# Splitting the last output-projection tile into two 256-column parts, with its norm, residual and store reworked

A Trainium2 kernel in raw Bass, reviewed for correctness before it was run.

## The reference

~~~python
import jax, jax.numpy as jnp
from jax import lax
import numpy as np
D_MODEL = 1024
BATCH = 1
SEQ = 512
DEPTH = 1
DEC_BATCH = 8
DEC_SEQ = 4
PAST_LEN = 1024
PAGE_SIZE = 128
MIX_WIDTH = D_MODEL
N_HEADS = 8
HEAD_DIM = 64
N_KV_HEADS = 4
KV_GROUP = N_HEADS // N_KV_HEADS
ATT_WIDTH = N_HEADS * HEAD_DIM
KV_WIDTH = N_KV_HEADS * HEAD_DIM
MOBA_BLOCK = 256
MOBA_TOP_K = 3
Q_BLOCK = 32
GM_WIDTH = MIX_WIDTH - ATT_WIDTH
GM_GROUPS = 8
GM_GROUP_DIM = GM_WIDTH // GM_GROUPS
GM_CHUNK = 128
IN_COLS = ATT_WIDTH + 2 * KV_WIDTH + ATT_WIDTH + 3 * GM_WIDTH
NORM_EPS = 1e-6
LN_EPS = 1e-5
kernel_name = "hymba_moba_gmlp_decoder_step"
def rms_norm(x, g):
    xf = x.astype(jnp.float32)
    y = xf * lax.rsqrt(jnp.mean(xf * xf, axis=-1, keepdims=True) + NORM_EPS)
    return (y * g.astype(jnp.float32)).astype(x.dtype)
def group_layer_norm(v, g):
    shp = v.shape
    vf = v.astype(jnp.float32).reshape(shp[:-1] + (GM_GROUPS, GM_GROUP_DIM))
    mu = jnp.mean(vf, axis=-1, keepdims=True)
    var = jnp.mean(jnp.square(vf - mu), axis=-1, keepdims=True)
    y = ((vf - mu) * lax.rsqrt(var + LN_EPS)).reshape(shp)
    return (y * g.astype(jnp.float32)).astype(v.dtype)
def to_blocks(k):
    B, L = k.shape[:2]
    lp = -(-L // MOBA_BLOCK) * MOBA_BLOCK
    k = jnp.pad(k, ((0, 0), (0, lp - L), (0, 0), (0, 0)))
    return k.reshape(B, lp // MOBA_BLOCK, MOBA_BLOCK, N_KV_HEADS, HEAD_DIM).transpose(0, 3, 1, 2, 4)
def moba_queries(q, qpos, kb, vb, kmean, k_own, v_own, own_blk):
    B, KVH, G, Q, D = q.shape
    nb = kb.shape[2]
    n_sel = min(MOBA_TOP_K, nb)
    scale = D ** -0.5
    gate = jnp.einsum('bkgqd,bknd->bkgqn', q, kmean).astype(jnp.float32)
    gate = jnp.where(jnp.arange(nb) < own_blk, gate, -jnp.inf)
    _, idx = lax.top_k(gate, n_sel)
    valid = idx < own_blk
    b_ix = jnp.arange(B)[:, None, None, None, None]
    h_ix = jnp.arange(KVH)[None, :, None, None, None]
    k_sel = kb[b_ix, h_ix, idx]
    v_sel = vb[b_ix, h_ix, idx]
    s_sel = jnp.einsum('bkgqd,bkgqmnd->bkgqmn', q, k_sel).astype(jnp.float32) * scale
    s_sel = jnp.where(valid[..., None], s_sel, -jnp.inf).reshape(B, KVH, G, Q, n_sel * MOBA_BLOCK)
    s_own = jnp.einsum('bkgqd,bknd->bkgqn', q, k_own).astype(jnp.float32) * scale
    kpos = own_blk * MOBA_BLOCK + jnp.arange(MOBA_BLOCK)
    s_own = jnp.where(kpos[None, :] <= qpos[:, None], s_own, -jnp.inf)
    p = jax.nn.softmax(jnp.concatenate([s_sel, s_own], axis=-1), axis=-1)
    p_sel = p[..., :n_sel * MOBA_BLOCK].reshape(B, KVH, G, Q, n_sel, MOBA_BLOCK).astype(vb.dtype)
    p_own = p[..., n_sel * MOBA_BLOCK:].astype(vb.dtype)
    return (jnp.einsum('bkgqmn,bkgqmnd->bkgqd', p_sel, v_sel)
            + jnp.einsum('bkgqn,bknd->bkgqd', p_own, v_own))
def moba_prompt(q, k, v):
    B, S = q.shape[:2]
    kb, vb = to_blocks(k), to_blocks(v)
    kmean = jnp.mean(kb.astype(jnp.float32), axis=3)
    qh = q.reshape(B, S, N_KV_HEADS, KV_GROUP, HEAD_DIM).transpose(0, 2, 3, 1, 4)
    nq = S // Q_BLOCK
    qc = jnp.moveaxis(qh.reshape(B, N_KV_HEADS, KV_GROUP, nq, Q_BLOCK, HEAD_DIM), 3, 0)
    def step(args):
        qi, c = args
        start = c * Q_BLOCK
        qpos = start + jnp.arange(Q_BLOCK)
        own = start // MOBA_BLOCK
        k_own = lax.dynamic_index_in_dim(kb, own, axis=2, keepdims=False)
        v_own = lax.dynamic_index_in_dim(vb, own, axis=2, keepdims=False)
        return moba_queries(qi, qpos, kb, vb, kmean, k_own, v_own, own)
    out = lax.map(step, (qc, jnp.arange(nq, dtype=jnp.int32)))
    return out.transpose(1, 0, 4, 2, 3, 5).reshape(B, S, ATT_WIDTH)
def moba_sample(q, k_new, v_new, k_past, v_past):
    B, T = q.shape[:2]
    past_len = k_past.shape[1]
    kb = to_blocks(jnp.concatenate([k_past, k_new], axis=1))
    vb = to_blocks(jnp.concatenate([v_past, v_new], axis=1))
    kmean = jnp.mean(kb.astype(jnp.float32), axis=3)
    qh = q.reshape(B, T, N_KV_HEADS, KV_GROUP, HEAD_DIM).transpose(0, 2, 3, 1, 4)
    pos = past_len + jnp.arange(T)
    def one(qi, p):
        own = p // MOBA_BLOCK
        k_own = lax.dynamic_index_in_dim(kb, own, axis=2, keepdims=False)
        v_own = lax.dynamic_index_in_dim(vb, own, axis=2, keepdims=False)
        return moba_queries(qi[:, :, :, None], p[None], kb, vb, kmean, k_own, v_own, own)[:, :, :, 0]
    out = jax.vmap(one, in_axes=(3, 0), out_axes=3)(qh, pos)
    return out.transpose(0, 3, 1, 2, 4).reshape(B, T, ATT_WIDTH)
def gmlp_branch(u_raw, v_raw, g_sgu, w_sp, b_sp):
    B, L, _ = v_raw.shape
    u = jax.nn.gelu(u_raw)
    v = group_layer_norm(jax.nn.gelu(v_raw), g_sgu)
    lp = -(-L // GM_CHUNK) * GM_CHUNK
    up = jnp.pad(u, ((0, 0), (0, lp - L), (0, 0)))
    vp = jnp.pad(v, ((0, 0), (0, lp - L), (0, 0)))
    vc = vp.reshape(B, lp // GM_CHUNK, GM_CHUNK, GM_GROUPS, GM_GROUP_DIM)
    w = jnp.where(jnp.tril(jnp.ones((GM_CHUNK, GM_CHUNK), dtype=bool)), w_sp, 0)
    mixed = jnp.einsum('gts,bcsgd->bctgd', w, vc) + b_sp.T[:, :, None]
    out = up * mixed.reshape(B, lp, GM_WIDTH)
    return out[:, :L], v
def hybrid_layer(x, attend, g_pre, w_in, g_sgu, w_sp, b_sp, w_out, g_post):
    B, L, _ = x.shape
    h = rms_norm(x, g_pre)
    z = h @ w_in
    o1 = ATT_WIDTH
    o2 = o1 + KV_WIDTH
    o3 = o2 + KV_WIDTH
    o4 = o3 + ATT_WIDTH
    o5 = o4 + GM_WIDTH
    o6 = o5 + GM_WIDTH
    q, k, v, ga, u, vs, gg = jnp.split(z, [o1, o2, o3, o4, o5, o6], axis=-1)
    q = q.reshape(B, L, N_HEADS, HEAD_DIM)
    k = k.reshape(B, L, N_KV_HEADS, HEAD_DIM)
    v = v.reshape(B, L, N_KV_HEADS, HEAD_DIM)
    att = attend(q, k, v)
    gm, v_rows = gmlp_branch(u, vs, g_sgu, w_sp, b_sp)
    mix = jnp.concatenate([att * jax.nn.silu(ga), gm * jax.nn.silu(gg)], axis=-1)
    y = x + rms_norm(mix @ w_out, g_post)
    return y, k, v, v_rows
def setup_inputs(seed: int = 0) -> dict:
    key = jax.random.key(seed)
    ks = jax.random.split(key, 14)
    n_pages = PAST_LEN // PAGE_SIZE
    n_used = DEC_BATCH * n_pages
    n_phys = n_used + max(1, n_used // 4)
    nrm = jax.random.normal
    page_table = jax.random.permutation(ks[4], n_phys)[:n_used].reshape(DEC_BATCH, n_pages).astype(jnp.int32)
    return {
        "x_prompt": nrm(ks[0], (BATCH, SEQ, D_MODEL), jnp.float32),
        "x_sample": nrm(ks[1], (DEC_BATCH, DEC_SEQ, D_MODEL), jnp.float32),
        "cache_k": nrm(ks[2], (DEPTH, n_phys, PAGE_SIZE, N_KV_HEADS, HEAD_DIM), jnp.float32),
        "cache_v": nrm(ks[3], (DEPTH, n_phys, PAGE_SIZE, N_KV_HEADS, HEAD_DIM), jnp.float32),
        "page_table": page_table,
        "g_pre": 1.0 + 0.05 * nrm(ks[5], (DEPTH, D_MODEL), jnp.float32),
        "w_in": nrm(ks[6], (DEPTH, D_MODEL, IN_COLS), jnp.float32) * D_MODEL ** -0.5,
        "g_sgu": 1.0 + 0.05 * nrm(ks[7], (DEPTH, GM_WIDTH), jnp.float32),
        "w_spatial": nrm(ks[8], (DEPTH, GM_GROUPS, GM_CHUNK, GM_CHUNK), jnp.float32) * GM_CHUNK ** -0.5,
        "b_spatial": 1.0 + 0.1 * nrm(ks[9], (DEPTH, GM_GROUPS, GM_CHUNK), jnp.float32),
        "w_out": nrm(ks[10], (DEPTH, MIX_WIDTH, D_MODEL), jnp.float32) * MIX_WIDTH ** -0.5,
        "g_post": 1.0 + 0.05 * nrm(ks[11], (DEPTH, D_MODEL), jnp.float32),
    }
def reference(x_prompt, x_sample, cache_k, cache_v, page_table, g_pre, w_in, g_sgu,
              w_spatial, b_spatial, w_out, g_post):
    db, n_pages = page_table.shape
    past_len = n_pages * cache_k.shape[2]
    yp, ys = x_prompt, x_sample
    kp_l, vp_l, ks_l, vs_l, sv_l = [], [], [], [], []
    for l in range(DEPTH):
        yp, kp, vp, _ = hybrid_layer(yp, moba_prompt, g_pre[l], w_in[l], g_sgu[l],
                                     w_spatial[l], b_spatial[l], w_out[l], g_post[l])
        k_past = cache_k[l][page_table].reshape(db, past_len, N_KV_HEADS, HEAD_DIM)
        v_past = cache_v[l][page_table].reshape(db, past_len, N_KV_HEADS, HEAD_DIM)
        def attend_sample(q, k, v, k_past=k_past, v_past=v_past):
            return moba_sample(q, k, v, k_past, v_past)
        ys, kn, vn, sv = hybrid_layer(ys, attend_sample, g_pre[l], w_in[l], g_sgu[l],
                                      w_spatial[l], b_spatial[l], w_out[l], g_post[l])
        kp_l.append(kp)
        vp_l.append(vp)
        ks_l.append(kn)
        vs_l.append(vn)
        sv_l.append(sv)
    new_k_prompt = jnp.stack(kp_l)
    new_v_prompt = jnp.stack(vp_l)
    new_k_sample = jnp.stack(ks_l)
    new_v_sample = jnp.stack(vs_l)
    new_sgu_v_sample = jnp.stack(sv_l)
    return (yp, ys, new_k_prompt, new_v_prompt, new_k_sample, new_v_sample, new_sgu_v_sample)
_drawn_inputs = setup_inputs
def setup_inputs(seed=0):
    import zlib
    import numpy as np
    out = dict(_drawn_inputs(seed))
    spreads = {}
    factors = {}
    for name, (base, spread) in spreads.items():
        noise = np.random.default_rng([zlib.crc32(name.encode()), seed]).standard_normal(out[name].shape)
        drawn = base * np.exp(spread * noise) if base else spread * noise
        out[name] = __import__('jax').numpy.asarray(drawn.astype(out[name].dtype))
    for name, factor in factors.items():
        out[name] = (out[name] * factor).astype(out[name].dtype)
    return out
~~~

## The kernel before

This version passed the check below.

Parts that the change does not touch are left out, as marked.

~~~python
from contextlib import ExitStack
import concourse.bass as bass
from concourse import mybir
fp32 = mybir.dt.float32
f32r = mybir.dt.float32r
bf16 = mybir.dt.bfloat16
i32 = mybir.dt.int32
ALU = mybir.AluOpType
ACT = mybir.ActivationFunctionType
AX = mybir.AxisListType
P = 128
D = 1024
KD = D // P
SEQ, DEC_B, DEC_T = 512, 8, 4
SMP = DEC_B * DEC_T
TOK = SEQ + SMP
HALVES = [slice(0, SEQ // 2), slice(SEQ // 2, TOK)]
WIDE = TOK - SEQ // 2
MIX_COLS = [slice(0, SEQ // 2), slice(SEQ // 2, SEQ)]
HEADS, KVH, HD = 8, 4, 64
KVW = KVH * HD
PAGE, PAGES = 128, 8
BLOCK = 256
NBLK = PAGE * PAGES // BLOCK
GRP, GCH = 8, 64
NEG = -1.0e30
RMS_EPS, LN_EPS = 1e-6, 1e-5
QSCALE = HD ** -0.5
Q_T, K_T, V_T, GA_T, U_T, VS_T, GG_T = 0, 4, 6, 8, 12, 16, 20
ORDER = ([("q", j, Q_T + j) for j in range(4)] + [("k", j, K_T + j) for j in range(2)]
# ... lines 31 to 33 left out
NT = len(ORDER)
TILE_OF = {(kind, j): n for n, (kind, j, _) in enumerate(ORDER)}
OUT_CHUNKS = [(hf, kp) for hf in range(2) for kp in range(4)]
NW = NT + len(OUT_CHUNKS)
TT = 5
ROWS = [P] * 4 + [SMP]
Y_ORDER = [4, 0, 1, 2, 3]
WARM = (4, 1, 1, 3)
UNITS = [(kvh, i) for kvh in range(KVH) for i in range(4)]
HALF_ORDER = [(0, 0), (1, 0), (2, 0), (0, 1), (1, 1), (2, 1)] + [(n, half) for n in range(3, NT) for half in range(2)]
HALF_AT = {nh: h for h, nh in enumerate(HALF_ORDER)}
# ... lines 45 to 107 left out
SCHEDULE = schedule()
T_OF, T_FREED_BY = {}, []
# ... lines 110 to 117 left out
Z_FREED_BY = [{"q": "dve", "k": "dve", "v": "act", "vs": "act", "u": "act", "ga": "dve", "gg": "dve"}[kind]
              for n, _ in HALF_ORDER for kind in [ORDER[n][0]]]
HALF_BEFORE = {}
# ... lines 121 to 124 left out
OUT_SPLITS = {("Y", 0): [1], ("Y", 1): [2, 4], ("Y", 2): [3, 5], ("Y", 3): [6], ("YS", 3): [7]}
SPLIT_ORDER = list(range(NT + 1)) + [NT + c for s_ in OUT_SPLITS.values() for c in s_]
GATE_HALVES = [2 * n + half for n, o in enumerate(ORDER) if o[0] in ("ga", "gg") for half in range(2)]
# ... lines 128 to 141 left out
MIX_N = position("MIX")
LNM_N = position("LNM")
# ... lines 144 to 149 left out
def build(nc, x_prompt, x_sample, cache_k, cache_v, page_table, g_pre, w_in, g_sgu, w_spatial,
# ... lines 151 to 161 left out
    with ExitStack() as ctx:
        def sem(name):
            return ctx.enter_context(nc.semaphore(name))
# ... lines 165 to 171 left out
        R_H = region(2 * KD * TOK * 4)
        act_hi = place("act_hi", [P, KD, TOK], f32r, R_H)
        act_lo = place("act_lo", [P, KD, TOK], f32r, R_H + KD * TOK * 4)
        ZB = 4 * TOK * 4
        R_Z = region(3 * ZB)
# ... lines 177 to 185 left out
        R_W = region(16384 + 16384)
# ... lines 187 to 189 left out
        R_Q = region(32768)
# ... lines 191 to 198 left out
        R_V = region(4096 + 8192 + 10240)
# ... lines 200 to 208 left out
        VW = KVW + 2
        R_P = 24576 + 4 * 4 * VW * 4
        R_D = region(R_P + 4096 + 4096)
# ... lines 212 to 241 left out
        R_O = region(2048)
# ... lines 243 to 260 left out
        R_OD = region(1024)
# ... lines 262 to 275 left out
        assert top[0] <= nc.sbuf_usable_end, (top[0], nc.sbuf_usable_end)
        x_ss, x_sd, x_rs = stat[:, 0:5], stat[:, 5:10], stat[:, 10:15]
        y_ss, y_sd, y_rs = stat[:, 15:25], stat[:, 25:30], stat[:, 30:35]
        omax = stat[:, 35:37]
        dstat = small("dstat", [P, 16])
        table_in = stat[:, 47:48]
        nm_d, y_b = dstat[:, 0:1], dstat[:, 8:13]
        drec = [dstat[:, 7:8], dstat[:, 13:14]]
        assert top[0] <= nc.sbuf_usable_end, (top[0], nc.sbuf_usable_end)
        def psum(name, cols):
            return ctx.enter_context(nc.psum_tensor(name, [P, cols], fp32))
        Z = [psum("Z0", 512), psum("Z1", 512)]
        T = [psum("T0", 512), psum("T1", 512)]
        S = psum("S", 1024)
        O = [psum("O0", 512), psum("O1", 512)]
        X_BANK = [[S[:, 0:512], S[:, 512:1024]], [O[0][:, :], O[1][:, :]], [O[0][:, :], O[1][:, :]],
                  [S[:, 0:512], S[:, 512:1024]], [T[1][:, 0:128], T[1][:, 128:256]]]
        Y = [[Z[0][:, :], S[:, 0:512], S[:, 512:1024], Z[1][:, :], O[0][:, :]],
             [T[1][:, :], O[1][:, :], Z[0][:, :], S[:, 0:512], T[0][:, :]]]
        x_in = [sem(f"x_in{t}") for t in range(TT)]
        xr_in = [sem(f"xr_in{t}") for t in range(TT)]
        gpre_in, wsp_in, b_in, gsgu_in, pages_in, gpost_in = (
            sem(n) for n in ("gpre_in", "wsp_in", "b_in", "gsgu_in", "pages_in", "gpost_in"))
        w_in_s = [sem("w_in0"), sem("w_in1")]
        w_first = [sem("w_first0"), sem("w_first1")]
        k_in = [sem(f"k_in{n}") for n in range(4)]
        v_in = [sem(f"v_in{n}") for n in range(4)]
        stored_kv = [sem("stored_kv0"), sem("stored_kv1")]
        stored_kvs = sem("stored_kvs")
        stored, stored_sgu = sem("stored"), sem("stored_sgu")
        consts_made = sem("consts_made")
        ones_made_g, g_placed = sem("ones_made_g"), sem("g_placed")
        warm_made, g_full = sem("warm_made"), sem("g_full")
        pool_step = sem("pool_step")
        wsp_masked = sem("wsp_masked")
        vn_done = sem("vn_done")
        ug_done = sem("ug_done")
# ... lines 313 to 360 left out
        def bank_free(eng, n):
# ... lines 362 to 364 left out
            else:
                eng.wait_ge(x_split, 2 * TT)
                eng.wait_ge(z_free["dve"], 3)
        def z_bank_free(eng, h):
# ... lines 369 to 377 left out
        def y_src(hf, tt):
            return Y[hf][tt] if tt < 4 else y_sum[:, hf, :]
        def mixed(k, cs):
            return zga[:, k, cs] if k < KVH else zgg[:, k - KVH, cs]
        def mix_ready(eng, k, half):
            eng.wait_ge(z_full, 2 * NT - 1 + half)
            if k < KVH:
                eng.wait_ge(att_done, 4 * k + 2 + 2 * half)
            else:
                eng.wait_ge(sp_done, k - KVH + 1)
        def w_slot_free(eng, n):
# ... lines 389 to 393 left out
            elif c in (6, 7):
                eng.wait_ge(y_full, 4 * (c - 3))
            elif c in (2, 3):
                eng.wait_ge(y_full, 4 * (c - 1))
            elif n >= 3:
                eng.wait_ge(z_full, HALF_AT[n - 2, 1] + 1)
        def w_tile(n):
            if n < NT:
                return w_raw[:, n // 2 % 2, :].rearrange("p (k c) -> p k c", k=KD)[:, :, (n % 2) * P:(n % 2 + 1) * P]
            return w_raw[:, n // 2 % 2, (n % 2) * D:(n % 2 + 1) * D]
        def w_split_tile(hi, n):
            if n == 2:
                return w2_hi[:, 1 if hi else 0, :].rearrange("p (k c) -> p k c", k=KD)
# ... lines 407 to 413 left out
        def _(sp):
            sp.dma_start(x_sb[:, 0, :], x_src[0]).then_inc(x_in[0], 16)
            sp.dma_start(x_sb[:, 1, :], x_src[1]).then_inc(x_in[1], 16)
            def load_w(m):
                if m >= 2:
                    for n in (2 * m - 4, 2 * m - 3):
                        sp.wait_ge(w_split[lo_by(n)], lo_count(n))
                    if 2 * (m - 2) >= NT:
                        sp.wait_ge(ys, m - 1 - NT // 2)
                if 2 * m < NT:
                    col = ORDER[2 * m][2] * P
                    dst, src = w_raw[:, m % 2, :].rearrange("p (k c) -> p k c", k=KD), w_in_v[:, :, col:col + 2 * P]
                    sp.dma_start(dst, src).then_inc(w_in_s[m % 2], 16)
                else:
                    for e in range(2):
                        hf, kp = OUT_CHUNKS[2 * m - NT + e]
                        dst = w_raw[:, m % 2, e * D:(e + 1) * D].rearrange("p (k c) -> p k c", k=2)
                        sp.dma_start(dst, w_out_v[:, 2 * kp:2 * kp + 2, hf * 512:(hf + 1) * 512]).then_inc(w_in_s[m % 2], 16)
            def pages(b, part):
                at = b * PAGES + 4 * part
                return nc.values_load_multi_w_load_instructions(pages_i[0:1, at:at + 4], engines=(mybir.EngineType.SP,),
                                                                min_val=0, max_val=n_phys - 1)[1]
            def load_k(m):
                ids = page_ids[m] = pages(m // 2, m % 2)
                if m >= 4:
                    sp.wait_ge(kt_done, m - 3)
                for j, at in enumerate(ids):
                    sp.dma_start(k_slot(m)[32 * j:32 * j + 32, :, :], cache_k[0, bass.ds(at, 1)].rearrange("a (q s) h d -> s (a q) (h d)", s=32))\
                        .then_inc(k_in[m % 4], 16)
            def load_v(m):
                r, pg = m // PAGES, m % PAGES
                if m >= 4:
                    sp.wait_ge(dpv, m - 3)
                for b in range(4):
                    at = page_ids[2 * (4 * r + b) + pg // 4][pg % 4]
                    sp.dma_start(v_ring[:, m % 4, b, 0:KVW], cache_v[0, bass.ds(at, 1)].rearrange("a s h d -> (a s) (h d)"))\
                        .then_inc(v_in[m % 4], 16)
            def load_first(e):
                dst = w_raw[:, 0, :].rearrange("p (k c) -> p k c", k=KD)[:, :, e * P:(e + 1) * P]
                sp.dma_start(dst, w_in_v[:, :, e * P:(e + 1) * P]).then_inc(w_first[e], 16)
            page_ids = {}
            load_first(0)
            load_first(1)
            for tt in (2, 3, 4):
                sp.dma_start(x_sb[0:ROWS[tt], tt, :], x_src[tt]).then_inc(x_in[tt], 16)
            sp.dma_start(pages_i[:, :], page_table.rearrange("(o b) p -> o (b p)", o=1)).then_inc(pages_in, 16)
            load_w(1)
            sp.wait_ge(pages_in, 16)
            for m in range(4):
                load_k(m)
# ... lines 464 to 467 left out
                queue.append((HALF_BEFORE["KTR", m - 4] + 0.5, load_k, m))
            for m in range(16):
                if m < 4:
                    queue.append((13.8 + 1.3 * m, load_v, m))
                else:
                    step = ("DPV", (m - 4) // 8, (m - 4) % 8)
                    queue.append((HALF_BEFORE[step] + 0.6, load_v, m))
            queue.sort(key=lambda q: q[0])
            rest_at = HALF_BEFORE["PSC", 15] + 0.7
            done_x = False
            for at, load, m in queue:
                if at > rest_at and not done_x:
                    done_x = True
                    sp.wait_ge(psc, 2 * len(UNITS))
                    for tt in range(TT):
                        sp.dma_start(x_res[0:ROWS[tt], tt, :], x_src[tt]).then_inc(xr_in[tt], 16)
                load(m)
            for n, tt in enumerate(Y_ORDER):
                for hf in range(2):
                    sp.wait_ge(y_done, 2 * n + hf + 1)
                    cs = slice(hf * 512, (hf + 1) * 512)
                    sp.dma_start(y_dst[tt][:, cs], y_sb[0:ROWS[tt], tt, cs]).then_inc(stored, 16)
            sp.wait_ge(stored, 16 * 2 * TT)
            sp.wait_ge(stored_sgu, 16)
            for n in range(2):
                sp.wait_ge(stored_kv[n], 2 * 32)
            sp.wait_ge(stored_kvs, 32)
        @block.gpsimd
        def _(pool):
            count = [0]
            def link(ins):
                count[0] += 1
                ins.then_inc(pool_step, 1)
                pool.wait_ge(pool_step, count[0])
            nc.gpsimd.memset(warm[:, :], 1.0).then_inc(warm_made, 1)
            nc.gpsimd.memset(ones_sq[:, :], 1.0).then_inc(ones_made_g, 1)
            nc.gpsimd.memset(ident[:, :], 0.0).then_inc(pool_step, 1)
            nc.gpsimd.memset(ident_h[:, :], 0.0).then_inc(pool_step, 1)
            nc.gpsimd.memset(causal[:, :], 0.0).then_inc(pool_step, 1)
            nc.gpsimd.memset(own_mask[:, :, :], 0.0).then_inc(pool_step, 1)
            nc.gpsimd.memset(bd_mask[:, :, :], 1.0).then_inc(pool_step, 1)
            nc.gpsimd.memset(ind_k[:, :, :], 1.0).then_inc(pool_step, 1)
            count[0] = 6
            pool.wait_ge(pool_step, 6)
            def select(t, pattern, op, fill, base, mult):
                link(nc.gpsimd.affine_select(out=t, in_=t, pattern=pattern, compare_op=op, fill=fill,
                                             base=base, channel_multiplier=mult))
# ... lines 515 to 527 left out
            split_lo(2)
            pool.wait_ge(xn_done, 2 * TT)
            nc.gpsimd.memset(v_ring[:, :, :, KVW:VW], 1.0).then_inc(ones_made, 1)
            pool.dma_start(wsp[:, :, :], w_spatial[0].rearrange("g t s -> t g s")).then_inc(wsp_in, 16)
# ... lines 532 to 548 left out
            for s in SCHEDULE:
# ... lines 550 to 563 left out
                elif kind == "DOT" and s[1] == 1:
                    pool.wait_ge(dpv, 2 * PAGES)
                    for e in range(2):
                        pool.dma_start(b_bc[e * HD:(e + 1) * HD, :, :],
                                       b_spatial[0].rearrange("(o g e) t -> e o g t", e=2, o=1)[e].broadcast_to([HD, 4, P])).then_inc(b_in, 16)
                    pool.dma_start(g_post_bc[:, :], g_post[0:1, :].broadcast_to([P, D])).then_inc(gpost_in, 16)
                elif kind == "LNM":
                    tt = s[1]
                    R = ROWS[tt]
# ... lines 573 to 575 left out
                    pool.wait_ge(lnmul_done, n + 1)
                    nc.gpsimd.tensor_tensor(vn[0:R, tt, :], vn[0:R, tt, :], g_sgu_bc[0:R, :], ALU.mult).then_inc(vn_done, 1)
                    if tt == 4:
                        pool.wait_ge(vn_done, n + 1)
                        pool.dma_start(sgu_sample[0].rearrange("b t c -> (b t) c"), vn[0:SMP, 4, :]).then_inc(stored_sgu, 16)
                elif kind == "ZE" and ORDER[s[1]][0] == "gg" and s[2] == 1:
                    j = ORDER[s[1]][1]
                    pool.wait_ge(z_free["dve"], freed(Z_FREED_BY, 2 * s[1] + 1)[1])
                    pool.wait_ge(z_free["act"], freed(Z_FREED_BY, 2 * TILE_OF["u", j] + 1)[1])
                    nc.gpsimd.tensor_tensor(zu[:, j, :], zu[:, j, :], zgg[:, j, :], ALU.mult).then_inc(ug_done, 1)
        @block.scalar
        def _(act):
# ... lines 588 to 592 left out
            def split_hi(n):
# ... lines 594 to 596 left out
                else:
                    act.wait_ge(w_in_s[n // 2 % 2], w_load_count(n))
                nc.scalar.activation(w_split_tile(True, n), w_tile(n), ACT.Copy).then_inc(w_hi_done, 1)
            def x_stats(tt):
                R = ROWS[tt]
                act.wait_ge(x_in[tt], 16)
                link(nc.scalar.activation(x_sq[0:R, :], x_sb[0:R, tt, :], ACT.Square, accum_out=x_ss[0:R, tt:tt + 1]))
                nc.scalar.activation(x_sd[0:R, tt:tt + 1], x_ss[0:R, tt:tt + 1], ACT.Sqrt, scale=1.0 / D, bias=RMS_EPS).then_inc(x_std, 1)
            def take(n, dst, src):
                act.wait_ge(t_full, n + 1)
# ... lines 607 to 610 left out
            for s in SCHEDULE:
                kind = s[0]
                if kind == "XT":
                    tt = s[1]
                    R = ROWS[tt]
# ... lines 616 to 630 left out
                elif kind == "Z":
# ... lines 632 to 673 left out
                    else:
                        g = GATE_HALVES.index(h)
                        if g >= 2:
                            act.wait_ge(z_free["dve"], freed(Z_FREED_BY, GATE_HALVES[g - 2])[1])
                        nc.scalar.activation(th[:, g % 2, 0:wide], bank[:, 0:wide], ACT.Tanh, scale=0.5).then_inc(z_hi, 1)
                elif kind == "WT":
                    n = T_OF[s]
                    for e in range(2):
                        take(n + e, wspT[:, 4 * e:4 * e + 4, :], T[(n + e) % 2][:, :].rearrange("p (g t) -> p g t", g=4))
                elif kind == "KVN":
                    n, tt = T_OF[s], s[1]
                    R = ROWS[tt]
# ... lines 686 to 693 left out
                elif kind == "DEX":
# ... lines 695 to 699 left out
                    for n in range(8):
                        cs = slice(n * P, (n + 1) * P)
                        nc.scalar.activation(pd[:, cs], S[:, cs], ACT.Exp, bias=bbias[:, n // 2, n % 2:n % 2 + 1])
                    nc.scalar.activation(p_own[:, :], own_s[:, r, :], ACT.Exp, bias=nm_d).then_inc(d_exp, 1)
                elif kind == "DPT":
                    r, n = s[1], T_OF[s]
# ... lines 706 to 711 left out
                elif kind == "VSN":
                    tt = s[1]
                    R = ROWS[tt]
# ... lines 715 to 717 left out
                    else:
                        act.wait_ge(stored_kv[0], 2 * 32)
                    nc.scalar.activation(ln_sq[0:R, :], vn[0:R, tt, :], ACT.Square).then_inc(sq_done, 1)
                elif kind == "LN":
                    act.wait_ge(ssq_done, TT)
                    nc.scalar.activation(ln_std[:, 0:4, :], ln_var[:, 0:4, :], ACT.Sqrt, scale=1.0 / GCH, bias=LN_EPS).then_inc(lnstd_done, 1)
                    nc.scalar.activation(ln_std[0:SMP, 4, :], ln_var[0:SMP, 4, :], ACT.Sqrt, scale=1.0 / GCH, bias=LN_EPS).then_inc(lnstd_done, 1)
                elif kind == "PSC":
                    u = s[1]
# ... lines 727 to 755 left out
                elif kind == "MIX":
                    k, half = s[1], s[2]
                    mix_ready(act, k, half)
                    nc.scalar.activation(act_hi[:, k, MIX_COLS[half]], mixed(k, MIX_COLS[half]), ACT.Copy).then_inc(mix_hi, 1)
                elif kind == "YF":
                    hf = s[1]
# ... lines 762 to 766 left out
                elif kind in ("Y", "YS", "YH", "Y2"):
                    for c in OUT_SPLITS.get(s, []):
                        split_hi(NT + c)
                    def squares(hf, tt):
                        n = TT * hf + (tt if hf == 0 else Y_ORDER.index(tt))
                        if tt < 4:
                            act.wait_ge(y_full, 4 * (4 if hf else 3) + tt + 1)
                        else:
                            act.wait_ge(y_fold, hf + 1)
                        if n:
                            act.wait_ge(y_sq, n)
                        R = ROWS[tt]
                        nc.scalar.activation(ln_sq[0:R, :], y_src(hf, tt), ACT.Square,
                                             accum_out=y_ss[0:R, 5 * hf + tt:5 * hf + tt + 1]).then_inc(y_sq, 1)
                        return n + 1
                    if kind == "YH":
                        for tt in range(TT):
                            squares(0, tt)
                    elif kind == "Y2":
                        tt = s[1]
                        R = ROWS[tt]
                        act.wait_ge(y_sq, squares(1, tt))
                        act.wait_ge(y_bias, 1)
                        nc.scalar.activation(y_sd[0:R, tt:tt + 1], y_ss[0:R, 5 + tt:6 + tt], ACT.Sqrt, scale=1.0 / D,
                                             bias=y_b[0:R, tt:tt + 1]).then_inc(y_std, 1)
        @block.vector
        def _(dve):
            chain = [0]
            def link(ins):
                chain[0] += 1
                ins.then_inc(dve_chain, 1)
                dve.wait_ge(dve_chain, chain[0])
            def split_lo(n):
                dve.wait_ge(w_hi_done, split_count(n))
                nc.vector.tensor_tensor(w_split_tile(False, n), w_tile(n), w_split_tile(True, n).bitcast(fp32), ALU.subtract)\
                    .then_inc(w_split["dve"], 1)
            def x_norm(tt):
                R = ROWS[tt]
                dve.wait_ge(x_std, tt + 1)
                link(nc.vector.reciprocal(x_rs[0:R, tt:tt + 1], x_sd[0:R, tt:tt + 1]))
                if tt >= 3:
                    dve.wait_ge(xt_full, 2 * tt - 4)
                for kk in range(2):
# ... lines 810 to 812 left out
                    nc.vector.scalar_tensor_tensor(xn[0:R, tt % 3, cs], x_sb[0:R, tt, cs], x_rs[0:R, tt:tt + 1], T[kk][0:R, :],
                                                   ALU.mult, ALU.mult).then_inc(xn_done, 1)
            nc.vector.memset(g_rows[:, :], 0.0).then_inc(dve_chain, 1)
            chain[0] += 1
# ... lines 817 to 820 left out
            for s in SCHEDULE:
                kind = s[0]
                if kind == "XT":
                    tt = s[1]
                    R = ROWS[tt]
# ... lines 826 to 879 left out
                elif kind == "WT":
                    dve.wait_ge(consts_made, 2)
                    link(nc.vector.tensor_reduce(ind[:, :], ind_k[:, :, :].rearrange("p k x -> p x k"), AX.X, ALU.add))
                    nc.vector.tensor_scalar(off[:, :], ind[:, :], -NEG, NEG, ALU.mult, ALU.add).then_inc(dve_chain, 1)
                    chain[0] += 1
                    link(nc.vector.tensor_reduce(page_pair[:, :], ind[:, :].rearrange("p (u e) -> p u e", e=2), AX.X, ALU.add))
# ... lines 886 to 975 left out
                elif kind == "DOT":
                    r, n = s[1], T_OF[s]
                    dve.wait_ge(t_full, n + 1)
                    for odd in range(2):
# ... lines 980 to 982 left out
                        for g in range(2):
                            ins = nc.vector.tensor_copy(att_s[g * HD:(g + 1) * HD, :, 16 * r:16 * r + 16].rearrange("p (c o) (b t) -> p o c b t", o=2, t=DEC_T)[:, odd],
                                                        heads[:, :, :, 0, :, g])
                            ins.then_inc(t_free["dve"] if odd and g else dve_chain, 1)
                    chain[0] += 3
                elif kind == "VSN":
                    tt, n = s[1], T_OF[s]
                    R = ROWS[tt]
# ... lines 991 to 994 left out
                    nc.vector.scalar_tensor_tensor(vt, ln_mu[0:R, 0, :].unsqueeze(2).broadcast_to([R, GRP, GCH]), -1.0 / GCH, src,
                                                   ALU.mult, ALU.add).then_inc(t_free["dve"], 1)
                    dve.wait_ge(sq_done, tt + 1)
                    nc.vector.tensor_reduce(ln_var[0:R, tt, :], ln_sq[0:R, :].rearrange("p (g c) -> p g c", g=GRP), AX.X, ALU.add).then_inc(ssq_done, 1)
                elif kind == "LN":
                    dve.wait_ge(lnstd_done, 2)
                    nc.vector.reciprocal(ln_rstd[:, 0:4, :], ln_std[:, 0:4, :]).then_inc(dve_chain, 1)
                    chain[0] += 1
                    link(nc.vector.reciprocal(ln_rstd[0:SMP, 4, :], ln_std[0:SMP, 4, :]))
                elif kind == "LNM":
                    tt = s[1]
                    R = ROWS[tt]
                    vt = vn[0:R, tt, :].rearrange("p (g c) -> p g c", g=GRP)
                    nc.vector.tensor_tensor(vt, vt, ln_rstd[0:R, tt, :].unsqueeze(2).broadcast_to([R, GRP, GCH]), ALU.mult).then_inc(lnmul_done, 1)
                elif kind == "PSC":
                    u = s[1]
# ... lines 1011 to 1017 left out
                elif kind == "PN":
                    u = s[1]
                    keys = P * (UNITS[u][1] + 1)
                    for g in range(2):
                        dve.wait_ge(p_exp, 2 * u + g + 1)
                        link(nc.vector.reciprocal(rsum[:, u % 2, g:g + 1], psums[:, u % 2, g:g + 1]))
                        part = probs[:, u % 2, g, 0:keys]
                        nc.vector.tensor_scalar(part, part, rsum[:, u % 2, g:g + 1], 0.5, ALU.mult, ALU.mult).then_inc(p_norm, 1)
                elif kind == "PTR":
                    u, n = s[1], T_OF[s]
# ... lines 1028 to 1034 left out
                elif kind == "ATT":
# ... lines 1036 to 1042 left out
                    part = zga[:, kvh, i * P:(i + 1) * P]
                    nc.vector.tensor_tensor(part, part, O[o_bank(u)][:, 256:256 + P], ALU.mult).then_inc(att_done, 1)
                elif kind == "SP":
                    gp, n = s[1], T_OF[s]
# ... lines 1047 to 1050 left out
                    nc.vector.tensor_tensor(sp_sum[:, :].rearrange("p (c t) -> p c t", t=P), T[n % 2][:, :].rearrange("p (c t) -> p c t", t=P),
                                                 b_bc[:, gp, :].unsqueeze(1).broadcast_to([P, 4, P]), ALU.add).then_inc(t_free["dve"], 1)
                    dve.wait_ge(t_free["dve"], freed(T_FREED_BY, n)[1])
                    dve.wait_ge(ug_done, gp + 1)
                    nc.vector.scalar_tensor_tensor(zgg[:, gp, 0:SEQ], sp_sum[:, :], 0.5, zu[:, gp, 0:SEQ], ALU.mult, ALU.mult).then_inc(sp_done, 1)
                elif kind == "SPS":
                    n = T_OF[s]
# ... lines 1058 to 1065 left out
                    nc.vector.scalar_tensor_tensor(zgg[:, :, SEQ:TOK], sp_sum[:, 0:4 * SMP].rearrange("p (g x) -> p g x", g=4), 0.5,
                                                   zu[:, :, SEQ:TOK], ALU.mult, ALU.mult).then_inc(sp_done, 1)
                elif kind == "AS":
                    dve.wait_ge(z_free["dve"], freed(Z_FREED_BY, 2 * TILE_OF["ga", 3] + 1)[1])
                    dve.wait_ge(t_free["dve"], freed(T_FREED_BY, T_OF["DOT", 1])[1])
                    nc.vector.tensor_tensor(zga[:, :, SEQ:TOK], zga[:, :, SEQ:TOK], att_s[:, :, :], ALU.mult).then_inc(as_done, 1)
                elif kind == "MIX":
                    k, cs = s[1], MIX_COLS[s[2]]
                    dve.wait_ge(mix_hi, MIX_N[s] + 1)
                    nc.vector.tensor_tensor(act_lo[:, k, cs], mixed(k, cs),
                                            act_hi[:, k, cs].bitcast(fp32), ALU.subtract).then_inc(mix_done, 1)
                elif kind == "YF":
                    hf = s[1]
# ... lines 1079 to 1081 left out
                    link(nc.vector.tensor_tensor(total, total, y_part[:, 2, :], ALU.add))
                    nc.vector.tensor_tensor(total, total, Y[hf][4][0:SMP, :], ALU.add).then_inc(y_fold, 1)
                elif kind in ("Y", "YS", "YH", "Y2"):
                    for c in OUT_SPLITS.get(s, []):
                        split_lo(NT + c)
                    def scaled(hf, tt, n):
                        R = ROWS[tt]
                        cs = slice(hf * 512, (hf + 1) * 512)
                        dve.wait_ge(y_sq, n + 1)
                        nc.vector.tensor_tensor(y_sb[0:R, tt, cs], y_src(hf, tt), g_post_bc[0:R, cs], ALU.mult).then_inc(y_out, 1)
                    if kind == "YH":
                        dve.wait_ge(ppv, len(UNITS))
                        dve.wait_ge(gpost_in, 16)
                        for tt in range(TT):
                            scaled(0, tt, tt)
                        nc.vector.tensor_scalar(y_b[:, 0:4], y_ss[:, 0:4], 1.0 / D, RMS_EPS, ALU.mult, ALU.add).then_inc(dve_chain, 1)
                        chain[0] += 1
                        dve.wait_ge(dve_chain, chain[0])
                        nc.vector.tensor_scalar(y_b[0:SMP, 4:5], y_ss[0:SMP, 4:5], 1.0 / D, RMS_EPS, ALU.mult, ALU.add).then_inc(y_bias, 1)
                    elif kind == "Y2":
                        tt = s[1]
                        n = TT + Y_ORDER.index(tt)
                        R = ROWS[tt]
                        scaled(1, tt, n)
                        dve.wait_ge(y_std, n - TT + 1)
                        link(nc.vector.reciprocal(y_rs[0:R, tt:tt + 1], y_sd[0:R, tt:tt + 1]))
                        dve.wait_ge(xr_in[tt], 16)
                        for hf in range(2):
                            cs = slice(hf * 512, (hf + 1) * 512)
                            dve.wait_ge(y_out, n + 1 if hf else tt + 1)
                            nc.vector.scalar_tensor_tensor(y_sb[0:R, tt, cs], y_sb[0:R, tt, cs], y_rs[0:R, tt:tt + 1],
                                                           x_res[0:R, tt, cs], ALU.mult, ALU.add).then_inc(y_done, 1)
        @block.tensor
        def _(pe):
            mm = nc.tensor.matmul
            def turn(n, col, in_, rows, out_rows):
                return nc.tensor.transpose(T[n % 2][0:out_rows, col:col + rows], in_, ident[0:rows, 0:rows])
            def busy(n, bank=Z[1]):
                for _ in range(n):
                    mm(bank[:, :], warm[:, 0:P], warm[:, :], start=True, stop=True)
            pe.wait_ge(warm_made, 1)
            busy(WARM[0])
            pe.wait_ge(ones_made_g, 1)
            for kk in range(2):
                pe.wait_ge(g_placed, kk + 1)
                mm(T[kk][:, :], ones_sq[:, :], g_rows[:, 512 * kk:512 * kk + 512], start=True, stop=True).then_inc(g_full, 1)
            pe.wait_ge(consts_made, 1)
            busy(WARM[1])
            def turn_x(tt):
                R = ROWS[tt]
                if tt == 2:
                    pe.wait_ge(x_split, 4)
                if tt == 3:
                    pe.wait_ge(x_split, 2)
                if tt == 4:
                    pe.wait_ge(xn_done, 2 * TT)
                for kk in range(2):
                    pe.wait_ge(xn_done, 2 * tt + kk + 1)
                    for k in range(4):
                        last = nc.tensor.transpose(X_BANK[tt][kk][:, k * R:(k + 1) * R],
                                                   xn[0:R, tt % 3, (4 * kk + k) * P:(4 * kk + k + 1) * P], ident[0:R, 0:R])
                    last.then_inc(xt_full, 1)
                    if tt < 2:
                        busy(WARM[3] if (tt, kk) == (1, 1) else WARM[2])
            def project(hf, tt, kp, first, end):
                R = ROWS[tt]
                for e in range(2):
                    k = 2 * kp + e
                    wh, wl = (w_split_tile(hi, NT + 4 * hf + kp)[:, e * 512:(e + 1) * 512] for hi in (True, False))
                    mm(Y[hf][tt][0:R, :], act_hi[:, k, tokens(tt)], wh, start=(first and e == 0), stop=False)
                    mm(Y[hf][tt][0:R, :], act_lo[:, k, tokens(tt)], wh, start=False, stop=False)
                    last = mm(Y[hf][tt][0:R, :], act_hi[:, k, tokens(tt)], wl, start=False, stop=(end and e == 1))
                return last
            for s in SCHEDULE:
                kind, n = s[0], T_OF[s]
                if kind == "XT":
                    if s[1] < 2:
                        turn_x(s[1])
                elif kind == "Z":
                    t, half = s[1], s[2]
                    h = HALF_AT[t, half]
                    z_bank_free(pe, h)
                    cols = HALVES[half]
                    out = z_bank(h)[:, 0:cols.stop - cols.start]
                    wh, wl = w_split_tile(True, t), w_split_tile(False, t)
                    if h < 3:
                        pe.wait_ge(w_hi_done, t + 1)
                        pe.wait_ge(x_hi, 4)
                        if h == 2:
                            pe.wait_ge(xn_done, 2 * TT)
                        for k in range(KD):
                            mm(out, wh[:, k, :], act_hi[:, k, cols], start=(k == 0), stop=False)
# ... lines 1174 to 1187 left out
                    if h == 3:
                        pe.wait_ge(x_split, 2 * TT)
                    if half == 0:
                        pe.wait_ge(w_hi_done, split_count(t))
# ... lines 1192 to 1206 left out
                elif kind == "WB":
# ... lines 1208 to 1210 left out
                    pe.wait_ge(t_free[by], count)
                    mm(T[n % 2][0:SMP, 0:GRP * DEC_T], rep4[:, :], wspT[0:DEC_T, :, 0:DEC_T], start=True, stop=True).then_inc(t_full, 1)
                elif kind == "KVN":
                    tt = s[1]
# ... lines 1215 to 1290 left out
                elif kind == "PSC":
# ... lines 1292 to 1305 left out
                    for g in range(2):
                        mm(S[:, g * 512 + i * P:g * 512 + (i + 1) * P], ident_h[:, :], causal[:, :], start=False, stop=True, skip_group_check=True).then_inc(psc, 1)
                elif kind == "PTR":
                    u = s[1]
# ... lines 1310 to 1333 left out
                elif kind == "SP":
                    gp = s[1]
                    bank_free(pe, n)
                    pe.wait_ge(vn_done, TT)
                    for c in range(4):
                        for e in range(2):
# ... lines 1340 to 1356 left out
                    elif p == 1:
                        pe.wait_ge(sp_done, 5)
                    elif p == 2:
                        by, count = freed(T_FREED_BY, [n for n in range(len(T_FREED_BY)) if n % 2 == 0][-1])
                        pe.wait_ge(t_free[by], count)
                    for g in range(4):
                        last = mm(Y[hf][4][g * SMP:(g + 1) * SMP, :], mixed(4 * (p % 2) + g, slice(SEQ, TOK)),
                                  w_raw[:, m % 2, g * 512:(g + 1) * 512], start=(p % 2 == 0), stop=(p % 2 == 1))
                    last.then_inc(ys, 1)
                elif kind == "Y":
                    c = s[1]
                    pe.wait_ge(w_split[lo_by(NT + c)], lo_count(NT + c))
                    if c == 0:
                        pe.wait_ge(z_free["dve"], freed(Z_FREED_BY, 2 * NT - 1)[1])
                        pe.wait_ge(p_exp, 2 * len(UNITS))
                    for tt in range(4):
                        for e in range(2):
                            pe.wait_ge(mix_done, MIX_N["MIX", 2 * c + e, tt // 2] + 1)
                        last = project(0, tt, c, c == 0, c == 3)
                        last.then_inc(y_full, 1)
                elif kind == "Y2" and s[1] < 4:
                    tt = s[1]
                    if tt == 0:
                        for use in (len(T_FREED_BY) - 2, len(T_FREED_BY) - 1):
                            by, count = freed(T_FREED_BY, use)
                            pe.wait_ge(t_free[by], count)
                        pe.wait_ge(att_done, len(UNITS))
                    if tt == 2:
                        pe.wait_ge(y_out, 2)
                    for c in range(4):
                        if tt == 0:
                            pe.wait_ge(w_split["dve"], lo_count(NT + 4 + c))
                        last = project(1, tt, c, c == 0, c == 3)
                    last.then_inc(y_full, 1)
    return nc
_INS = ["x_prompt", "x_sample", "cache_k", "cache_v", "page_table", "g_pre", "w_in", "g_sgu",
        "w_spatial", "b_spatial", "w_out", "g_post"]
_OUTS = [(1, SEQ, D), (DEC_B, DEC_T, D), (1, 1, SEQ, KVH, HD), (1, 1, SEQ, KVH, HD),
         (1, DEC_B, DEC_T, KVH, HD), (1, DEC_B, DEC_T, KVH, HD), (1, DEC_B, DEC_T, GRP * GCH)]
def kernel(**inputs):
    import numpy as np
    import concourse.bacc as bacc
    from concourse.bass_utils import run_bass_kernel_spmd
    nc = bacc.Bacc("TRN2", target_bir_lowering=False, num_devices=1)
    arrays, args = {}, []
    for name in _INS:
        a = np.ascontiguousarray(inputs[name])
        arrays[f"in_{name}"] = a
        args.append(nc.dram_tensor(f"in_{name}", a.shape, mybir.dt.from_np(a.dtype), kind="ExternalInput").ap())
    for n, shape in enumerate(_OUTS):
        args.append(nc.dram_tensor(f"out_{n}", shape, fp32, kind="ExternalOutput").ap())
# ... lines 1408 to 1411 left out
~~~

## The change

The last output tile (tokens 384 to 511, second column half) is projected as two 256-column parts in separate PSUM banks. Its squares and gain multiply can then start on the first part while TensorE still works on the second. The first part's sum of squares is folded into the norm bias early, so the closing Sqrt needs only the second part's sum. The last row tile then gets one 1024-column residual operation and one store in place of two, to shorten the kernel's tail.

~~~diff
--- before.py
+++ after.py
@@ -290,9 +290,10 @@
         O = [psum("O0", 512), psum("O1", 512)]
         X_BANK = [[S[:, 0:512], S[:, 512:1024]], [O[0][:, :], O[1][:, :]], [O[0][:, :], O[1][:, :]],
                   [S[:, 0:512], S[:, 512:1024]], [T[1][:, 0:128], T[1][:, 128:256]]]
         Y = [[Z[0][:, :], S[:, 0:512], S[:, 512:1024], Z[1][:, :], O[0][:, :]],
-             [T[1][:, :], O[1][:, :], Z[0][:, :], S[:, 0:512], T[0][:, :]]]
+             [T[1][:, :], O[1][:, :], Z[0][:, :], None, T[0][:, :]]]
+        Y_LAST = [S[:, 0:256], S[:, 512:768]]
         x_in = [sem(f"x_in{t}") for t in range(TT)]
         xr_in = [sem(f"xr_in{t}") for t in range(TT)]
         gpre_in, wsp_in, b_in, gsgu_in, pages_in, gpost_in = (
             sem(n) for n in ("gpre_in", "wsp_in", "b_in", "gsgu_in", "pages_in", "gpost_in"))
@@ -482,13 +483,13 @@
                     for tt in range(TT):
                         sp.dma_start(x_res[0:ROWS[tt], tt, :], x_src[tt]).then_inc(xr_in[tt], 16)
                 load(m)
             for n, tt in enumerate(Y_ORDER):
-                for hf in range(2):
+                for hf in range(2 if n < TT - 1 else 1):
                     sp.wait_ge(y_done, 2 * n + hf + 1)
-                    cs = slice(hf * 512, (hf + 1) * 512)
+                    cs = slice(hf * 512, (hf + 1) * 512) if n < TT - 1 else slice(0, D)
                     sp.dma_start(y_dst[tt][:, cs], y_sb[0:ROWS[tt], tt, cs]).then_inc(stored, 16)
-            sp.wait_ge(stored, 16 * 2 * TT)
+            sp.wait_ge(stored, 16 * (2 * TT - 1))
             sp.wait_ge(stored_sgu, 16)
             for n in range(2):
                 sp.wait_ge(stored_kv[n], 2 * 32)
             sp.wait_ge(stored_kvs, 32)
@@ -784,8 +785,21 @@
                             squares(0, tt)
                     elif kind == "Y2":
                         tt = s[1]
                         R = ROWS[tt]
+                        if tt == Y_ORDER[-1]:
+                            for part in range(2):
+                                act.wait_ge(y_full, 4 * 3 + tt + 1 + part)
+                                act.wait_ge(y_sq, 2 * TT - 1 + part)
+                                if part:
+                                    act.wait_ge(y_bias, 1)
+                                at = 5 + tt if part == 0 else tt
+                                nc.scalar.activation(ln_sq[:, 0:256], Y_LAST[part], ACT.Square, accum_out=y_ss[:, at:at + 1]).then_inc(y_sq, 1)
+                            act.wait_ge(y_sq, 2 * TT + 1)
+                            act.wait_ge(y_bias, 2)
+                            nc.scalar.activation(y_sd[:, tt:tt + 1], y_ss[:, tt:tt + 1], ACT.Sqrt, scale=1.0 / D,
+                                                 bias=y_b[:, tt:tt + 1]).then_inc(y_std, 1)
+                            continue
                         act.wait_ge(y_sq, squares(1, tt))
                         act.wait_ge(y_bias, 1)
                         nc.scalar.activation(y_sd[0:R, tt:tt + 1], y_ss[0:R, 5 + tt:6 + tt], ACT.Sqrt, scale=1.0 / D,
                                              bias=y_b[0:R, tt:tt + 1]).then_inc(y_std, 1)
@@ -1101,8 +1115,24 @@
                     elif kind == "Y2":
                         tt = s[1]
                         n = TT + Y_ORDER.index(tt)
                         R = ROWS[tt]
+                        if tt == Y_ORDER[-1]:
+                            for part in range(2):
+                                cs = slice(512 + 256 * part, 768 + 256 * part)
+                                dve.wait_ge(y_sq, 2 * TT + part)
+                                nc.vector.tensor_tensor(y_sb[:, tt, cs], Y_LAST[part], g_post_bc[:, cs], ALU.mult).then_inc(y_out, 1)
+                                if part == 0:
+                                    dve.wait_ge(y_bias, 1)
+                                    nc.vector.scalar_tensor_tensor(y_b[:, tt:tt + 1], y_ss[:, 5 + tt:6 + tt], 1.0 / D, y_b[:, tt:tt + 1],
+                                                                   ALU.mult, ALU.add).then_inc(y_bias, 1)
+                            dve.wait_ge(y_std, TT)
+                            link(nc.vector.reciprocal(y_rs[:, tt:tt + 1], y_sd[:, tt:tt + 1]))
+                            dve.wait_ge(xr_in[tt], 16)
+                            dve.wait_ge(y_out, 2 * TT + 1)
+                            nc.vector.scalar_tensor_tensor(y_sb[:, tt, :], y_sb[:, tt, :], y_rs[:, tt:tt + 1], x_res[:, tt, :], ALU.mult, ALU.add)\
+                                .then_inc(y_done, 1)
+                            continue
                         scaled(1, tt, n)
                         dve.wait_ge(y_std, n - TT + 1)
                         link(nc.vector.reciprocal(y_rs[0:R, tt:tt + 1], y_sd[0:R, tt:tt + 1]))
                         dve.wait_ge(xr_in[tt], 16)
@@ -1142,16 +1172,15 @@
                                                    xn[0:R, tt % 3, (4 * kk + k) * P:(4 * kk + k + 1) * P], ident[0:R, 0:R])
                     last.then_inc(xt_full, 1)
                     if tt < 2:
                         busy(WARM[3] if (tt, kk) == (1, 1) else WARM[2])
-            def project(hf, tt, kp, first, end):
-                R = ROWS[tt]
+            def project(hf, tt, kp, first, end, out, part=slice(0, 512)):
                 for e in range(2):
                     k = 2 * kp + e
-                    wh, wl = (w_split_tile(hi, NT + 4 * hf + kp)[:, e * 512:(e + 1) * 512] for hi in (True, False))
-                    mm(Y[hf][tt][0:R, :], act_hi[:, k, tokens(tt)], wh, start=(first and e == 0), stop=False)
-                    mm(Y[hf][tt][0:R, :], act_lo[:, k, tokens(tt)], wh, start=False, stop=False)
-                    last = mm(Y[hf][tt][0:R, :], act_hi[:, k, tokens(tt)], wl, start=False, stop=(end and e == 1))
+                    wh, wl = (w_split_tile(hi, NT + 4 * hf + kp)[:, e * 512 + part.start:e * 512 + part.stop] for hi in (True, False))
+                    mm(out, act_hi[:, k, tokens(tt)], wh, start=(first and e == 0), stop=False)
+                    mm(out, act_lo[:, k, tokens(tt)], wh, start=False, stop=False)
+                    last = mm(out, act_hi[:, k, tokens(tt)], wl, start=False, stop=(end and e == 1))
                 return last
             for s in SCHEDULE:
                 kind, n = s[0], T_OF[s]
                 if kind == "XT":
@@ -1371,9 +1400,9 @@
                         pe.wait_ge(p_exp, 2 * len(UNITS))
                     for tt in range(4):
                         for e in range(2):
                             pe.wait_ge(mix_done, MIX_N["MIX", 2 * c + e, tt // 2] + 1)
-                        last = project(0, tt, c, c == 0, c == 3)
+                        last = project(0, tt, c, c == 0, c == 3, Y[0][tt])
                         last.then_inc(y_full, 1)
                 elif kind == "Y2" and s[1] < 4:
                     tt = s[1]
                     if tt == 0:
@@ -1382,12 +1411,19 @@
                             pe.wait_ge(t_free[by], count)
                         pe.wait_ge(att_done, len(UNITS))
                     if tt == 2:
                         pe.wait_ge(y_out, 2)
+                    if tt == Y_ORDER[-1]:
+                        pe.wait_ge(y_out, 3)
+                        for part in range(2):
+                            for c in range(4):
+                                last = project(1, tt, c, c == 0, c == 3, Y_LAST[part], slice(256 * part, 256 * part + 256))
+                            last.then_inc(y_full, 1)
+                        continue
                     for c in range(4):
                         if tt == 0:
                             pe.wait_ge(w_split["dve"], lo_count(NT + 4 + c))
-                        last = project(1, tt, c, c == 0, c == 3)
+                        last = project(1, tt, c, c == 0, c == 3, Y[1][tt])
                     last.then_inc(y_full, 1)
     return nc
 _INS = ["x_prompt", "x_sample", "cache_k", "cache_v", "page_table", "g_pre", "w_in", "g_sgu",
         "w_spatial", "b_spatial", "w_out", "g_post"]
~~~

## The check

The check is the build for the chip, then a run in the instruction-level simulator with its race detector on. The run must end, and the outputs must be finite and agree with the reference within bounds. The ways it can end:

A. it passes
B. a data race: two accesses to the same memory (SBUF, PSUM or DRAM) that nothing orders, a PSUM bank conflict among them
C. a semaphore race: a wait that different increments can meet, or an increment or clear that is not ordered with a wait and can change what the wait sees
D. deadlock or hang: instructions wait on each other for ever, whether the build finds the cycle, the simulator stops, or the run times out
E. NaN or inf turns up in an output or on the way
F. wrong values: finite, but they differ from the reference by more than the check allows
G. a read of memory that was never written or still holds another tile's data, or an access out of bounds
H. the build refuses the kernel: no space, an operand or instruction that the hardware rules do not allow, or a check of the builder such as low-precision accumulation
I. the chip stops the program with an error

## The review, before the run

**Least trusted place: the ScalarE wait on `y_full` for the new parts.**

TensorE increments `y_full` as follows:
- Each "Y" step has `last.then_inc(y_full, 1)` inside `for tt in range(4)`. Four steps give 16.
- "Y2" adds one each for tt = 0, 1 and 2, reaching 17, 18 and 19.
- The split tile adds one per part. Part 0 makes it 20 and part 1 makes it 21.

The old reader agrees with this count. `squares` waits for `4 * (4 if hf else 3) + tt + 1`, which for hf = 1 and tt = 3 is 20.

The new branch waits with `act.wait_ge(y_full, 4 * 3 + tt + 1 + part)`. With tt = 3 that is 16 for part 0 and 17 for part 1. Both are four short, because the base is the one for the first half. ScalarE already waited for 19 in `squares(1, 2)`, so neither wait can block.

Nothing else holds ScalarE back:
- `y_sq >= 9` and `y_sq >= 10` are met by ScalarE's own earlier squares.
- `y_bias >= 1` comes from VectorE's work on the first half.
- None of these depends on TensorE's tt = 3 matmuls.

After tile 2, ScalarE does one 512-column Square and a one-column Sqrt, then reads `Y_LAST[0]`. Meanwhile TensorE runs 24 matmuls (4 chunks × 2 × 3) into `S[:, 0:256]`, then 24 more into `S[:, 512:768]`. The read can meet an open accumulation group or the old first-half values.

VectorE inherits the fault. Its multiply from `Y_LAST[part]` waits only for `y_sq >= 10 + part`, which the premature Squares signal. So two engines read PSUM that TensorE writes, with no order between them. The Trainium skill's PSUM page says that accesses by two engines to one bank and quadrant at once are a collision, and that the hardware does not arbitrate. Wrong values would follow too, but the race detector should report the unordered pair first.

**Checked and found safe**
- Bank reuse by TensorE: `S[:, 0:512]` and `S[:, 512:1024]` held the first half's tiles 1 and 2. `pe.wait_ge(y_out, 3)` covers VectorE's reads. Each of those followed the matching Square through `y_sq`, so ScalarE is covered too.
- The parts lie in different 2 KiB banks, so the second `start=True` does not disturb the first group.
- `y_sq`: nine before the last tile, then 10 and 11. The waits for 9, 10 and 11 match, and they serialise reuse of `ln_sq`.
- `y_ss`: part 0 writes column 8. Part 1 overwrites column 3, whose old value VectorE read before it issued the `y_bias` = 1 instruction, behind a `dve_chain` wait. ScalarE waits for `y_bias` 1.
- `y_bias` goes to 2 after `y_b[:, 3]` gains column 8 / D. Sqrt waits for 2 and for `y_sq` 11, so the mean of squares is complete in form.
- `y_out`: nine before, then 10 and 11. The final operation waits for 11, and the first-half columns were signalled long before.
- `y_std` reaches TT = 5, and VectorE waits for it.
- `y_done`: 8 + 1 = 9, and the store waits for `2 * 4 + 0 + 1 = 9`.
- `stored`: nine DMAs × 16 = 144, which equals `16 * (2 * TT - 1)`.
- `project`: weight slices `e * 512 + part` stay inside each 512-column piece. Output and moving widths are both 256. The other callers pass full 128-row tiles.
- `Y[1][3] = None` is never used, because every tt = 3 second-half path takes the new branch and then `continue`.
- No wait exceeds its final count, so a hang is unlikely.

**Chances**: A 3%, B 89%, C 2%, D 1%, E 1%, F 2%, G 1%, H 1%, I 0%.

Forecast: B

## The result

The version failed with a data race.

~~~text
PsumBankConflict: PSUM bank conflict (core 0): Activation READ(S) and the earlier PE WRITE(S) both use PSUM bank 4, partitions 0-31, and nothing orders them: the earlier instruction is PE instruction #1914 and engine Activation is only synchronized with PE instructions through #1902. Two engines may not access one 2048-byte PSUM bank within the same 32-partition quadrant at the same time, reads included and whether or not their bytes overlap (here partitions 0-127 on PE and 0-127 on Activation): the bank is one single-ported RAM per partition and the hardware does not arbitrate. On trn2 the NEFF runs to completion and NRT reports TRAINIUM_NC_ERROR_TYPE_PSUM_COLLISION (NRT_EXEC_COMPLETED_WITH_ERR, code 1004), a colliding read can return corrupted data and a colliding Activation or DVE write is mostly dropped; measured for every pairing of a PE write, an Activation read or write and a DVE read or write in one block, clean across quadrants and across banks. Order the two with a semaphore wait, or put them on different banks. (neuron-cc's scheduler fences such pairs, in a pass concourse does not run; Tile serializes the accesses to each PSUM bank.)
Prior Instruction I-5348 :  PE Matmult out=[dt.float32@S_set:[[1024, 128], [1, 256]]] in=[dt.float32r@w2_lo_75_set+1536:[[2048, 128], [1, 256]], dt.float32r@act_hi_49_set+2016:[[4352, 128], [1, 128]]] start_tensor_calc=False stop_tensor_calc=False tile_size=(128, 128) tile_position=(0, 0) 
Current Instruction I-2104 : ACT Activation wait:S[y_sq]>=9 out=[dt.float32@ln_sq_72_set:[[512, 128], [1, 256]], dt.float32@stat_128_set+23:[[48, 128], [1, 1]]] in=[dt.float32@S_set:[[1024, 128], [1, 256]], 0, 1, 0] func=ActivationFunctionType.Square  update:S[y_sq]++1
~~~

## The repair

A later version passed the same check. Against the failing version:

~~~diff
--- before.py
+++ after.py
@@ -782,19 +782,19 @@
                         return n + 1
                     if kind == "YH":
                         for tt in range(TT):
                             squares(0, tt)
                     elif kind == "Y2":
                         tt = s[1]
                         R = ROWS[tt]
                         if tt == Y_ORDER[-1]:
                             for part in range(2):
-                                act.wait_ge(y_full, 4 * 3 + tt + 1 + part)
+                                act.wait_ge(y_full, 4 * 4 + tt + 1 + part)
                                 act.wait_ge(y_sq, 2 * TT - 1 + part)
                                 if part:
                                     act.wait_ge(y_bias, 1)
                                 at = 5 + tt if part == 0 else tt
                                 nc.scalar.activation(ln_sq[:, 0:256], Y_LAST[part], ACT.Square, accum_out=y_ss[:, at:at + 1]).then_inc(y_sq, 1)
                             act.wait_ge(y_sq, 2 * TT + 1)
                             act.wait_ge(y_bias, 2)
                             nc.scalar.activation(y_sd[:, tt:tt + 1], y_ss[:, tt:tt + 1], ACT.Sqrt, scale=1.0 / D,
                                                  bias=y_b[:, tt:tt + 1]).then_inc(y_std, 1)
~~~

## Why

**The fault.** In its new branch for the last tile, ScalarE waits with `act.wait_ge(y_full, 4 * 3 + tt + 1 + part)`. With tt = 3 that means 16 for part 0 and 17 for part 1.

TensorE raises `y_full` once per tile and chunk in the "Y" steps, 4 × 4 = 16. It raises it again after second-half tiles 0, 1 and 2, reaching 17, 18 and 19. The split tile raises it once per part, so part 0 is announced by 20 and part 1 by 21.

The base `4 * 3` belongs to the first half. The unchanged helper writes both bases, `4 * (4 if hf else 3) + tt + 1`, and gives 20 for the second half at tt = 3. Both new waits are four short. In `squares(1, 2)` ScalarE had already waited for 19, so neither could hold it. The other waits, on `y_sq` and `y_bias`, do not depend on TensorE's work for this tile.

**How the message comes about.** The ACT instruction writes its accumulator to `stat` + 23. `y_ss` starts at column 15 of `stat` and `at` is 5 + 3 = 8, so this is the part 0 Square. It also shows `y_sq` >= 9, which is `2 * TT - 1`.

The PE instruction writes `S` columns 0 to 255. Its stationary operand is `act_hi` + 2016, which is 3 × 544 + 384: k = 3 and tokens from 384, hence chunk c = 1, e = 1. Its moving operand is a low weight half, so it is the third matmul of that e. That makes it the twelfth of part 0's 24 matmuls, with `stop_tensor_calc=False`.

At the write that the message names, the group was therefore still open. The message puts ScalarE's knowledge of PE at #1902, twelve before #1914. This fits the last matmul of tile 2, the one behind the count 19, if the instructions between are those twelve matmuls. The bank is 4, the first bank of `S` after `Z0`, `Z1`, `T0` and `T1`.

**The repair.** One line changes: `act.wait_ge(y_full, 4 * 4 + tt + 1 + part)`. The waits become 20 and 21, the counts raised by each part's final matmul. A Square now starts only after its own part's accumulation has ended.

VectorE's reads are ordered by the same line. They wait for `dve.wait_ge(y_sq, 2 * TT + part)`, which the Squares signal, and the Squares now follow the matmuls. ScalarE or VectorE may still read part 0 while TensorE writes part 1, but those are different banks.

This removes the cause and does not merely quiet the check, since it restores the producer-to-consumer order. The rest of the change stayed as it was and passed: the two banks, `project` with its `out` and `part`, the bias folding, the merged store and its count of 9 × 16.

**Not settled.** The run stopped at the first conflict. That part 1's read and VectorE's multiplies were just as unordered follows from the code, but no run reported them. How far off the outputs would have been without the checker is also not shown.

## On a chip

Yes, it would do harm: a ScalarE read overlapping a TensorE write in one bank and quadrant raises a collision error (status 1004) and can return corrupted data. Even without an exact overlap, ScalarE and VectorE could take a partial sum into the row norm and the output. The first rests on the Trainium skill's page "PSUM — Partial Sum Buffer" and the tool message, the second on the code.

## The review in hindsight

The forecast was right, and so was its cause. The deciding step was to count every increment of `y_full` (16, then 17, 18, 19, then 20 and 21) and set it against "With tt = 3 that is 16 for part 0 and 17 for part 1." Comparing with the base in `squares` showed why the number was four short.

The review then asked whether any other wait would happen to hold ScalarE back. It found that `squares(1, 2)` had already passed 19, and that `y_sq` and `y_bias` do not depend on TensorE's work for this tile. That turned a wrong number into a sure race. The message confirms it: the Square of part 0, with `y_sq` >= 9, is unordered with a matmul in the middle of that part's accumulation group. The safe items on `y_bias`, `y_out`, `y_done` and `stored` are borne out by the repaired version, which kept those lines and passed.

## What to carry to other kernels

When a special case copies a wait out of a shared helper, work out its value with real numbers and find the very increment that reaches it. A threshold that the waiter has already passed orders nothing new, and it does not hang, so in reading it is the count that shows the fault. When a second engine waits on the first consumer's semaphore, as VectorE does here on `y_sq`, check the first wait with extra care, because the whole chain inherits its mistake.
